# A change to a kernel

A Trainium2 kernel in raw Bass. Each change is traced through the code before it is run; then its result is given, and at the end why.

## The inputs

From the reference program:

~~~python
D_MODEL = 1024
BATCH = 1
SEQ = 256
DEPTH = 2
CHUNK = 64
HG_HEADS = 4
HG_DK = 128
HG_W = HG_HEADS * HG_DK
RET_HEADS = 4
RET_DK = 128
RET_DV = 256
RET_QK = RET_HEADS * RET_DK
RET_V = RET_HEADS * RET_DV
ML_HEADS = 4
ML_DK = 128
ML_DV = 256
ML_QK = ML_HEADS * ML_DK
ML_V = ML_HEADS * ML_DV
CONV_W = 4
D_FF = 4 * D_MODEL
EPS = 1e-6
GATE_CAP = 15.0
ROPE_BASE = 10000.0
N_EVEN = (DEPTH + 1) // 2
N_ODD = DEPTH // 2
EVEN_IN = 4 * HG_W + 2 * RET_QK + 2 * RET_V
EVEN_OUT = HG_W + RET_V
ODD_IN = 2 * ML_QK + 2 * ML_V + 2 * ML_HEADS
DEPTH_2 = 1
N_HEADS_ATTN = 8
HEAD_DIM = 64
ATTN_WIDTH = N_HEADS_ATTN * HEAD_DIM
MOBA_BLOCK = 256
MOBA_TOPK = 3
Q_CHUNK = 32
ROPE_THETA = 500000.0
ROT_DIM = HEAD_DIM // 4
CONV_WIDTH = 512
CONV_K = 3
N_BRANCH = 2
IN_COLS = 3 * ATTN_WIDTH + 3 * CONV_WIDTH + N_BRANCH * D_MODEL
N_GROUPS = 4
EXPERTS_PER_GROUP = 8
N_EXPERTS = N_GROUPS * EXPERTS_PER_GROUP
TOPK_IN_GROUP = 2
D_EXPERT = 512
MOE_BLOCK = 128
N_MOD = 6
def setup_inputs(seed=0):
    out = dict(first_inputs(seed))
    for name, value in second_inputs(seed + 1).items():
        if name != "x":
            out[name + "_2"] = value
    return out
def setup_inputs(seed=0):
    import zlib
    import numpy as np
    out = dict(_drawn_inputs(seed))
    spreads = {}
    factors = {'hg_lower_bound': 2.865,
     'od_conv_b': 6.742,
     'b_ada_2': 5.265,
     'g_norm1_2': 8.0,
     'g_norm2_2': 35.877,
     'g_q_2': 64.0,
     'g_k_2': 64.0,
     'conv_b_2': 64.0,
     'b_rg_2': 64.0,
     'b_re_2': 64.0,
     'w_pa_2': 3.709}
    for name, (base, spread) in spreads.items():
        noise = np.random.default_rng([zlib.crc32(name.encode()), seed]).standard_normal(out[name].shape)
        drawn = base * np.exp(spread * noise) if base else spread * noise
        out[name] = __import__('jax').numpy.asarray(drawn.astype(out[name].dtype))
    for name, factor in factors.items():
        out[name] = (out[name] * factor).astype(out[name].dtype)
    return out
~~~

## The kernel

This version passes the check below. Parts that the changes do not touch are left out, as marked.

~~~python
from contextlib import ExitStack
import numpy as np
import concourse.bass as bass
from concourse import mybir
F32 = mybir.dt.float32
ALU = mybir.AluOpType
ACT = mybir.ActivationFunctionType
AX = mybir.AxisListType
P = 128
T = 256
TT = T // P
D = 1024
KT = D // P
FF = 4096
EPS = 1e-6
NB = 512
# ... lines 17 to 21 left out
NE, NG, EG, DE = 32, 4, 8, 512
# ... lines 23 to 34 left out
B_MLP0 = B_EV_OUT + EV_OUT
B_OD_IN = B_MLP0 + MLP_B
B_OD_OUT = B_OD_IN + OD_IN
B_MLP1 = B_OD_OUT + OD_OUT
B_IN2 = B_MLP1 + MLP_B
B_PA = B_IN2 + 8
B_PB = B_IN2 + 10
B_IN2_AT = [B_IN2 + b for b in (0, 1, 2, 3, 4, 5, 6, 7, 9, 11)]
# ... lines 43 to 48 stand in the diff
C_PLACE = C_ONE + P
C_STEP = C_PLACE + 64
C_AHEAD = C_STEP + 8
C_TRI = C_AHEAD + 64
C_NEG = C_TRI + P
C_SEL = C_NEG + 3 * P
C_CS2 = C_SEL + 4 * P
C_KEEP = C_CS2 + 4 * 8
# ... lines 57 to 84 left out
QUADS = NE // GRP
# ... lines 86 to 121 left out
    half = 8
    inv = (500000.0 ** (-np.arange(0, 2 * half, 2, dtype=np.float32) / np.float32(2 * half))).astype(np.float32)
    ang = (pos[:, None] * inv[None, :]).astype(np.float32)
    for tt in range(TT):
# ... lines 126 to 147 left out
    for tt in range(TT):
# ... lines 149 to 151 left out
def block_program(nc, A, out):
    ctx = ExitStack()
    with ctx:
        sems = {}
        def sem(name):
            if name not in sems:
                sems[name] = ctx.enter_context(nc.semaphore(name))
            return sems[name]
# ... lines 160 to 163 left out
        X = sb("x_rows", P, TT, D)
        XA = sb("arena", P, TT * D + KT * T + AR_END)
        XH = XA[:, 0:TT * D + KT * T]
        XN = XH[:, 0:TT * D].rearrange("p (t n) -> p t n", t=TT)
        HT = XH[:, TT * D:TT * D + KT * T].rearrange("p (k t) -> p k t", k=KT)
# ... lines 169 to 173 left out
        CK = sb("constants", P, C_KEEP)
        GC = sb("g_cols", P, R_END)
        BC = sb("b_ada_cols", P, 48)
        MC = sb("mod_cols", P, 4, KT)
        GM = sb("gain_cols", P, 2, KT)
        ST = sb("stats", P, 256)
        HN = sb("head_gains", P, 128 + 256 + 256 + 128)
        RB = sb("router_bias", P, NG + NE)
        WR = sb("router_weights", P, KT, NG + NE)
        WG = sb("gate_weights", P, KT, 8)
        G4 = sb("gate_bias", 36, 4)
        PS = ctx.enter_context(nc.psum_tensor("PS", [P, 8, NB], F32))
# ... lines 186 to 239 left out
        AWH = [v.rearrange("p (k n) -> p k n", k=KT // ADA_PARTS)
# ... lines 241 to 280 left out
        MR = HT[:, 4:6, :].rearrange("p k t -> p (k t)")
        GY = PRF[:, 8 * K1:10 * K1].rearrange("p (t n) -> p t n", t=TT)
        YA1 = HT[:, 0:2, :].rearrange("p k t -> p (k t)")
        YSQ = [HT[:, 4:8, :].rearrange("p k t -> p (k t)"), PRF[:, 6 * K1:7 * K1]]
        CWC, SEL, RK = [HN[:, i * TT * NE:(i + 1) * TT * NE].rearrange("p (t e) -> p t e", t=TT) for i in range(3)]
        XG = X[:, 0, :].rearrange("p (k t) -> p k t", k=KT)
        SGU, HIDR = X[:, 1, 0:NB], X[:, 1, NB:D]
        HIDT = GA[:, 0, 0:NB].rearrange("p (k t) -> p k t", k=4)
        SWT = GA[:, 0, NB:NB + T]
        SEL1 = GA[:, 0, NB + T:D].rearrange("p (t e c) -> p t e c", t=TT, e=GRP)
# ... lines 291 to 296 stand in the diff
        ONE = CK[:, C_ONE:C_ONE + P]
        def colb(ap, n):
            return ap.unsqueeze(2).to_broadcast([P, ap.shape[1], n])
        def midb(ap, n):
            return ap.unsqueeze(1).to_broadcast([P, n, ap.shape[1]])
        def moe_slot(j):
            s = moe_block_slot(j)
            if s < WSLOTS:
# ... lines 305 to 326 left out
        def wn(s):
            return W[:, s, :].rearrange("p (k n) -> p k n", k=KT)
# ... lines 329 to 345 left out
        def small_loads(ld):
            ld("head_in", HN[:, 0:128], A["ev_hg_norm_g"][0].partition_broadcast(P))
            ld("head_in", HN[:, 128:384], A["ev_ret_norm_g"][0].partition_broadcast(P))
            ld("head_in", HN[:, 384:640], A["od_ml_norm_g"][0].partition_broadcast(P))
            ld("head_in", HN[:, 640:704], A["g_q_2"][0].partition_broadcast(P))
            ld("head_in", HN[:, 704:768], A["g_k_2"][0].partition_broadcast(P))
            ld("router_in", RB[:, 0:NG], A["b_rg_2"][0].partition_broadcast(P))
            ld("router_in", RB[:, NG:NG + NE], A["b_re_2"][0].partition_broadcast(P))
            ld("router_in", WR[:, :, 0:NG], A["w_rg_2"][0].rearrange("(p k) n -> p k n", p=P))
            ld("router_in", WR[:, :, NG:NG + NE], A["w_re_2"][0].rearrange("(p k) n -> p k n", p=P))
            ld("gate_in", WG[:, :, :], A["od_w_in"][0, :, 6 * NB:6 * NB + 8].rearrange("(k p) n -> p k n", p=P))
            ld("by_rows_in", BC[:, 24:40].rearrange("p (a k) -> p a k", a=2),
               A["b_ada_2"][0, 3 * D:5 * D].rearrange("(a p k) -> p a k", a=2, k=KT))
            ld("by_rows_in", BC[:, 40:48], A["g_norm2_2"][0].rearrange("(p k) -> p k", k=KT))
# ... lines 360 to 363 left out
        def _(sp):
            def load(b, src):
                s = slot_of(b)
                if b >= SLOTS:
                    sp.wait_ge(sem("block_used"), b - SLOTS + 1)
# ... lines 369 to 372 left out
            sp.dma_start(IDN, A["keep"][:, 0:P]).then_inc(sem("row0_in"), 16)
            sp.dma_start(X[:, 0, :], xv[:, 0, :]).then_inc(sem("x0_in"), 16)
            sp.dma_start(wn(0)[:, 0:4, :], first[:, 0:4, :]).then_inc(sem("first_low"), 16)
            sp.dma_start(X[:, 1, :], xv[:, 1, :]).then_inc(sem("x1_in"), 16)
            sp.dma_start(wn(0)[:, 4:8, :], first[:, 4:8, :]).then_inc(sem("slot0_full"), 16)
            def ld(name, dst, src):
                sp.dma_start(dst, src).then_inc(sem(name), 16)
# ... lines 380 to 401 left out
            def ada_load(l, i):
                n = ADA * ADA_PARTS * l + i
                if i >= len(AWH):
                    sp.wait_ge(sem("ada_free"), n - len(AWH) + 1)
                k = slice(i % ADA_PARTS * (KT // ADA_PARTS), (i % ADA_PARTS + 1) * (KT // ADA_PARTS))
                src = n_type(A["w_ada_2"][0], n // ADA_PARTS * NB)[:, k, :]
                sp.dma_start(AWH[i % len(AWH)], src).then_inc(sem(f"ada{i % len(AWH)}_full"), 16)
# ... lines 409 to 436 left out
            def slot_free(j, before):
                sp.wait_ge(sem("block_used"), before + (B_MOE + (j - NSLOT) // GRP * GRP + GRP))
            def last_load(x, half):
                e, at = NE - GRP + x, slice(half * NB, (half + 1) * NB)
                src = w2f[e * DE:(e + 1) * DE].rearrange("(p k) n -> p k n", p=P)
                dst = moe_slot(MOE_BLOCKS - GRP + x).rearrange("p (k n) -> p k n", k=4)
                sp.dma_start(dst[:, :, at], src[:, :, at]).then_inc(sem(f"last{half}_full"), 16)
            def round_loads(first, before, r):
                for j in range(first, NSLOT):
                    expert_load(j)
                for i, piece in enumerate(PIECES_OF_FIRST):
                    if i < 2:
                        sp.wait_ge(sem("first_rows"), 2 * r + 1 + i)
# ... lines 450 to 461 left out
            sp.wait_ge(sem("block_used"), B_PB + 1)
            expert_load(1)
            expert_load(2)
            sp.wait_ge(sem("block_used"), B_IN2_AT[9] + 1)
            expert_load(3)
            expert_load(4)
            sp.wait_ge(sem("part_sum"), len(SEVEN))
            expert_load(5)
            sp.wait_ge(sem("merged"), 2)
            expert_load(6)
            sp.wait_ge(sem("mg_T"), 3)
            expert_load(7)
# ... lines 474 to 480 stand in the diff
            sp.dma_start(EARLY_ROWS[1], early[:, 1, :]).then_inc(sem("early_full"), 16)
            sp.dma_start(PRF[:, 2 * BW:2 * BW + 2 * D].rearrange("p (k n) -> p k n", k=2), early[:, 2:4, :])\
              .then_inc(sem("early_full"), 16)
            round_loads(NSLOT, 0, 0)
            n_rounds = rounds(sp)
            with sp.If(n_rounds > 1):
                with sp.Fori(1, n_rounds) as r:
                    sp.wait_ge(sem("block_used"), r * MOE_BLOCKS + B_MOE)
                    round_loads(0, r * MOE_BLOCKS, r)
            out_v = out[0].rearrange("(t p) n -> p t n", p=P)
            for half in range(2):
                at = slice(half * NB, (half + 1) * NB)
                for tt in range(TT):
                    if half and tt:
                        sp.wait_ge(sem("x_final1"), 1)
                    else:
                        sp.wait_ge(sem("x_final0"), 2 * half + tt + 1)
                    sp.dma_start(out_v[:, tt, at], X[:, tt, at]).then_inc(sem("out_stored"), 16)
            sp.wait_ge(sem("out_stored"), 64)
        @block.gpsimd
        def _(pool):
            powers = [0]
            def power(a, b, n, name, count):
                powers[0] += 1
                pool.wait_ge(sem(name), count)
                nc.gpsimd.tensor_scalar(ST[:, a:b], ST[:, a:b], 1.0 / n, EPS, ALU.mult, ALU.add)\
                    .then_inc(sem("mean_ready"), 1)
                pool.wait_ge(sem("mean_ready"), powers[0])
                nc.gpsimd.tensor_tensor(ST[:, a:b], ST[:, a:b], ST[:, 192:192 + b - a], ALU.pow)\
                    .then_inc(sem("rstd_ready"), 1)
            def mean_power(at, other, name, count):
                powers[0] += 1
                pool.wait_ge(sem(name), count)
# ... lines 514 to 516 left out
                pool.wait_ge(sem("mean_ready"), powers[0])
                nc.gpsimd.tensor_tensor(ST[:, at:at + 1], ST[:, at:at + 1], ST[:, 192:193], ALU.pow)\
                    .then_inc(sem("rstd_ready"), 1)
# ... lines 520 to 527 left out
            def gains(r, name, count):
                pool.wait_ge(sem(name), count)
# ... lines 530 to 532 left out
            nc.gpsimd.memset(HT[:, 0, :], 1.0).then_inc(sem("filled"), 1)
# ... lines 534 to 547 left out
            for tt in range(TT):
                cos = midb(MX[:, M_CS + tt * 64:M_CS + tt * 64 + 64], 8)
                sin = midb(MX[:, M_CS + 128 + tt * 64:M_CS + 128 + tt * 64 + 64], 8)
# ... lines 551 to 557 left out
            pool.sem_inc(sem("rope_done"), 1)
# ... lines 559 to 562 left out
            gains(1, "res_done", 1)
            seam_powers(2)
            for tt in range(TT):
                power(16 + 4 * tt, 20 + 4 * tt, RV_D, "mix_sq", tt + 3)
            gains(2, "mix_T", 10)
            seam_powers(3)
            gains(3, "res_done", 3)
            seam_powers(4)
# ... lines 571 to 576 stand in the diff
            def quad(bank, srcs):
                for j, s in enumerate(srcs):
                    last = nc.tensor.transpose(PS[:, bank, j * P:(j + 1) * P], s, IDN)
                return last
            def tile_transposes(n, tt):
                for half in range(2):
                    pe.wait_ge(sem("xn_ready"), 4 * n + 2 * tt + half + 1)
                    quad(4 + 2 * tt + half, [XN[:, tt, (4 * half + j) * P:(4 * half + j + 1) * P] for j in range(4)])\
                        .then_inc(sem("xT_ready"), 1)
            def keep_warm(bank, n):
                for _ in range(n):
                    mm(PS[:, bank, :], IDN, CK[:, 0:NB], start=True, stop=True)
            def open_rows(tt, halves=(0, 1)):
                for half in halves:
                    mm(PS[:, 2 * tt + half, :], IDN, X[:, tt, half * NB:(half + 1) * NB],
                       start=True, stop=False, skip_group_check=True)
            def columns_ready(norm, tt, k):
                if norm >= 4:
                    pe.wait_ge(sem(("hT_ready", "hT_high")[k // 4]),
                               (20, 0)[k // 4] + 8 * (norm - 4) + 4 * tt + k % 4 + 1)
                elif k in ((0, 2, 4), (0, 4))[tt]:
                    pe.wait_ge(sem("hT_ready"), 5 * norm + (k // 2 + 1, k // 4 + 4)[tt])
            proj_n = [0]
            def proj_block(b, norm=None, behind=None):
# ... lines 601 to 607 left out
                for tt in range(TT):
                    for k in range(KT):
                        if norm is not None:
                            columns_ready(norm, tt, k)
                        if norm is not None and tt == 0 and k == (6 if norm else 5):
                            tile_transposes(norm, 1)
                        if n == 0 and tt == 0 and k == 4:
                            pe.wait_ge(sem("slot0_full"), 16)
                        last = mm(PS[:, 2 * (n % 2) + tt, :], HT[:, k, tt * P:(tt + 1) * P], wn(s)[:, k, :],
                                  start=(k == 0), stop=(k == KT - 1))
# ... lines 618 to 621 left out
            def first_cols(b, norm):
# ... lines 623 to 628 left out
                for tt in range(TT):
                    for j in range(4):
                        if tt == 0 and j == 3:
                            tile_transposes(norm, 1)
                        for k in range(KT):
                            if j == 0:
                                columns_ready(norm, tt, k)
# ... lines 636 to 638 left out
                            last = mm(PS[:, 2 * (n % 2) + j // 2, at:at + P], wn(s)[:, k, j * P:(j + 1) * P],
# ... lines 640 to 643 left out
            def seven_block(b, behind_first=None, ahead_of_last=None):
# ... lines 645 to 651 left out
                def product(at, lhs, rhs, first):
                    for k in range(4):
                        last = mm(at, lhs[:, k, :], rhs[:, k, :], start=(first and k == 0), stop=(k == 3),
                                  skip_group_check=not first)
# ... lines 656 to 660 left out
                product(x, HT[:, 0:4, 0:P], b11, True).then_inc(sem("proj_part"), 1)
# ... lines 662 to 671 left out
                product(z, HT[:, 4:8, 0:P], b21, True).then_inc(sem("proj_part"), 1)
# ... lines 673 to 676 left out
                product(x, HT[:, 4:8, P:T], t4, False).then_inc(sem("block_used"), 1)
                proj_n[0] += 1
            def seven_cols(b, ahead_of_last=None):
# ... lines 680 to 696 left out
                product(x, b11, HT[:, 0:4, 0:P], True).then_inc(sem("proj_part"), 1)
# ... lines 698 to 705 left out
                product(z, b21, HT[:, 4:8, 0:P], True).then_inc(sem("proj_part"), 1)
# ... lines 707 to 710 left out
                product(x, t4, HT[:, 4:8, P:T], False).then_inc(sem("block_used"), 1)
                proj_n[0] += 1
            def seven_out(b, lhs):
# ... lines 714 to 718 left out
                def product(at, rows, cols, first):
                    for k in range(2):
                        last = mm(at, rows[:, k, :], cols[:, k, :], start=(first and k == 0), stop=(k == 1),
                                  skip_group_check=not first)
# ... lines 723 to 757 left out
            def row_modulation(l, j):
                if j == 0:
                    pe.wait_ge(sem("y_rows"), 3 * l + 2)
                mm(PS[:, 2 + j, :], ONE, AC[:, 4 + j, :], start=True, stop=True).then_inc(sem("mod_rows"), 1)
            def out_block(b, lhs, k0, first, last_k, tile1=(), between=None):
# ... lines 763 to 773 left out
                for name, count in tile1:
                    pe.wait_ge(sem(name), count)
# ... lines 776 to 793 left out
            nc.tensor.transpose(PS[:, 0, 0:8], ROWS[0:8, 0:P], IDN[0:8, 0:8]).then_inc(sem("cols_ready"), 1)
# ... lines 795 to 908 left out
            def seven_up(l, g):
# ... lines 910 to 926 left out
                product(x, b11, HT[:, 0:4, 0:P], True).then_inc(sem("proj_part"), 1)
# ... lines 928 to 937 left out
                product(z, b21, HT[:, 4:8, 0:P], True).then_inc(sem("proj_part"), 1)
                pe.wait_ge(sem("part_read"), 4 * m + 4)
                pe.wait_ge(sem("col_sums"), 3 * m + 3)
                product(x, t4, HT[:, 4:8, P:T], False).then_inc(sem("block_used"), 1)
# ... lines 942 to 1040 left out
            for q in range(4):
                tt, half = q // 2, q % 2
                quad(4 + q, [PR[:, tt, (4 * half + j) * P:(4 * half + j + 1) * P] for j in range(4)])\
# ... lines 1044 to 1046 left out
            def logits(h):
# ... lines 1048 to 1051 left out
                mm(PS[:, bank, 0:P], T2[pr, h // 2, 0:P], T2[pr, 4 + h // 2, 0:P], start=True, stop=True)
                mm(PS[:, bank, P:3 * P], T2[pr, h // 2, P:T], T2[pr, 4 + h // 2, 0:T], start=True, stop=True)\
# ... lines 1054 to 1060 left out
            for q in range(6):
                if q >= 4:
                    pe.wait_ge(sem("at_pT"), q - 3)
                quad(4 + q % 4, [flat[:, 4 * q + j, :] for j in range(4)]).then_inc(sem("at_pT_raw"), 1)
            seven_block(B_IN2_AT[6])
            pe.wait_ge(sem("at_pT"), 6)
            for tt in range(TT):
                for h in range(AH):
                    o = PS[:, 6 + tt, h * AD:(h + 1) * AD]
                    v = slice(1024 + h * AD, 1024 + (h + 1) * AD)
                    for st in range(tt + 1):
                        last = mm(o, APT[:, 3 * h + tt + st, :], PR[:, st, v], start=(st == 0), stop=(st == tt))
            last.then_inc(sem("mix_out"), 1)
            pe.wait_ge(sem("u_ready"), 1)
            for tt in range(TT):
                quad(4 + tt, [PR[:, tt, 1536 + j * P:1536 + (j + 1) * P] for j in range(4)])\
# ... lines 1077 to 1080 left out
            for tt in range(TT):
                quad(4 + tt, [YA[:, tt, j * P:(j + 1) * P] for j in range(4)]).then_inc(sem("ya_T_raw"), 1)
            for tt in range(TT):
                quad(6 + tt, [PR[:, tt, 2048 + j * P:2048 + (j + 1) * P] for j in range(4)])\
# ... lines 1085 to 1089 left out
            seven_out(B_PB, YBT)
            def merged_T(half):
                pe.wait_ge(sem("merged"), half + 1)
                for tt in range(TT):
                    c = 3072 + half * NB
                    quad(4 + 2 * tt + half, [PR[:, tt, c + j * P:c + (j + 1) * P] for j in range(4)])\
                        .then_inc(sem("mg_T_raw"), 1)
# ... lines 1097 to 1125 stand in the diff
                          **when)
            counted(PS[:, 4, 0:P], CK[:, C_CAU:C_CAU + P], 0, start=True, stop=True)
            counted(PS[:, 4, P:2 * P], ONE, 0, start=True, stop=False)
            counted(PS[:, 4, P:2 * P], CK[:, C_CAU:C_CAU + P], 1, start=False, stop=True)\
                .then_inc(sem("places_raw"), 1)
            counted(PS[:, 5, 0:P], ONE, 0, start=True, stop=False)
            counted(PS[:, 5, 0:P], ONE, 1, start=False, stop=True).then_inc(sem("places_raw"), 1)
            mm(PS[:, 7, 0:P], IDN, CK[:, 0:P], start=True, stop=True)
            def gather(dts=range(KT)):
                for dt in dts:
                    for tt in range(TT):
                        last = mm(PS[:, 6 + dt // 4, (dt % 4) * P:(dt % 4 + 1) * P], XN[:, tt, dt * P:(dt + 1) * P],
# ... lines 1138 to 1140 left out
            def scatter(half, last_quad=False, at=slice(0, NB), done=True):
                for tt in range(TT):
                    last = mm(PS[:, 2 * tt + half, at], SWT[:, tt * P:(tt + 1) * P],
                              YSB[:, half * NB:(half + 1) * NB][:, at],
                              start=False, stop=last_quad, skip_group_check=True)
                    if last_quad and done:
                        last.then_inc(sem(("moe_half0", "moe_right0", "moe_half0", "moe_right1")[2 * tt + half]), 1)
            def quad_of_experts(q, r, first_round):
# ... lines 1149 to 1159 left out
                for kind in range(2):
# ... lines 1161 to 1163 left out
                    for k in range(KT):
                        if kind == 0:
                            pe.wait_ge(sem(("ex_xg0", "ex_xg1")[k // 4]), 4 * n + k % 4 + 1)
                        for x in range(GRP):
                            w = moe_slot(q * QB + kind * GRP + x).rearrange("p (k n) -> p k n", k=KT)
                            last = mm(PS[CAP * x:CAP * (x + 1), 4 + kind, :], XG[:, k, CAP * x:CAP * (x + 1)],
                                      w[:, k, :], start=(k == 0), stop=(k == KT - 1), tile_position=(0, CAP * x))
                        if q == 0 and kind == 0 and k in (1, 3):
                            last.then_inc(sem("first_rows"), 1)
                        if q == 0 and kind == 0 and k == 1:
                            gather(range(5, KT))
# ... lines 1175 to 1181 left out
                for j in range(4):
                    last = nc.tensor.transpose(PS[:, 4, j * P:(j + 1) * P], HIDR[:, j * P:(j + 1) * P], IDN)
                last.then_inc(sem("ex_T"), 1)
                pe.wait_ge(sem("ex_weights"), n + 1)
                for tt in range(TT):
                    last = nc.tensor.transpose(PS[:, 5, tt * P:(tt + 1) * P],
                                               SELW[:, tt, :, :].rearrange("p e c -> p (e c)"), IDN)
# ... lines 1189 to 1195 left out
                for half in range(2):
                    if last_quad:
                        if half:
# ... lines 1199 to 1201 left out
                            keep_warm(4, 1)
# ... lines 1203 to 1206 left out
                    for bank, col, width in parts:
                        for kk in range(4):
                            for x in range(GRP):
# ... lines 1210 to 1212 left out
                                last = mm(PS[CAP * x:CAP * (x + 1), bank, 0:width],
                                          HIDT[:, kk, CAP * x:CAP * (x + 1)],
                                          w[:, half * NB + col:half * NB + col + width], start=(kk == 0),
                                          stop=(kk == 3), tile_position=(0, CAP * x))
                        if bank == 7 and last_quad:
                            last.then_inc(sem("ex_quarter"), 1)
                    if half == 0:
# ... lines 1220 to 1225 stand in the diff
                    quad_of_experts(q, r, first_round)
                pe.wait_ge(sem("ex_y1"), (r + 1) * (QUADS + 1) - 1)
                scatter(1, True, slice(0, T), done=False)
                pe.wait_ge(sem("ex_y1"), (r + 1) * (QUADS + 1))
                scatter(1, True, slice(T, NB))
            expert_round(0, True)
            n_rounds = rounds(pe)
# ... lines 1233 to 1236 left out
        def _(act):
            a = nc.scalar.activation
            chain = [0]
            def link(ins):
                chain[0] += 1
                ins.then_inc(sem("act_step"), 1)
                act.wait_ge(sem("act_step"), chain[0])
            n_proj = [0]
            def evac(cols, func, scale=1.0):
# ... lines 1246 to 1248 left out
                a(PR[:, :, cols:cols + NB], src, func, scale=scale).then_inc(sem("proj_taken"), 1)
# ... lines 1250 to 1262 left out
            def part(b, i):
# ... lines 1264 to 1267 left out
                a(part_rows(b)[:, at:at + T], src, ACT.Copy).then_inc(sem("part_read"), 1)
# ... lines 1269 to 1271 left out
            def out_part(b, i):
                m = SEVEN.index(b)
                act.wait_ge(sem("proj_part"), 5 * m + i + 1)
                a(out_parts()[(0, 2, 1, 3)[i]], PS[:, 6 if i == 1 else 4, :], ACT.Copy).then_inc(sem("part_read"), 1)
            def finish(b, cols, func=ACT.Copy, scale=1.0):
# ... lines 1277 to 1279 left out
                last = a(PR[:, 1, cols:cols + T], PS[:, 2 * (n % 2), 0:T], func, scale=scale)
                if func != ACT.Copy or scale != 1.0:
                    top, low = PR[:, 0, cols:cols + NB], PR[:, 1, cols + T:cols + NB]
                    a(top, top, func, scale=scale)
                    last = a(low, low, func, scale=scale)
# ... lines 1285 to 1302 left out
            def stream_square(n, i):
                tt, at, to = PIECES[i]
                act.wait_ge(sem("x_new"), 3 * (n - 1) + i + 1)
                a(XN[:, tt, at], X[:, tt, at], ACT.Square, scale=D ** -0.5, accum_out=ST[:, to:to + 1])\
                    .then_inc(sem("x_sq"), 1)
            nc.scalar.dma_start(ROWS[0:8, 0:P], ROW_LOADS[0][2]).then_inc(sem("row0_in"), 16)
            act.wait_ge(sem("x0_in"), 16)
            a(XN[:, 0, :], X[:, 0, :], ACT.Square, scale=D ** -0.5, accum_out=ST[:, 0:1]).then_inc(sem("x_sq"), 1)
            act.wait_ge(sem("cols_ready"), 1)
            a(GC[:, 0:8], PS[:, 0, 0:8], ACT.Copy).then_inc(sem("cols_taken"), 1)
# ... lines 1313 to 1337 left out
            a(BC[:, 0:24], PS[:, 5, 0:24], ACT.Copy).then_inc(sem("cols_taken"), 1)
# ... lines 1339 to 1372 left out
            a(S01, PS[:, 4, :].rearrange("p (h t) -> p h t", h=4), ACT.Copy).then_inc(sem("hg_s01"), 1)
# ... lines 1374 to 1380 left out
            for q in range(4):
                tt, half = q // 2, q % 2
                act.wait_ge(sem("ret_T_raw"), q + 1)
                a(RT[:, 4 * half:4 * half + 4, tt * P:(tt + 1) * P],
                  PS[:, 4 + half, :].rearrange("p (h t) -> p h t", h=4), ACT.Copy).then_inc(sem("ret_T"), 1)
            parts(B_EV_IN + 9)
            finish(B_EV_IN + 9, 9 * NB, ACT.Silu)
            def high_half(n, tt):
                act.wait_ge(sem("gm_ready"), n - 3)
                act.wait_ge(sem("xT_ready"), 4 * n + 2 * tt + 2)
                for k in range(4, KT):
                    a(HT[:, k, tt * P:(tt + 1) * P], PS[:, 5 + 2 * tt, (k - 4) * P:(k - 3) * P],
                      ACT.Identity, bias=MC[:, 2 * (n - 4), k:k + 1], scale=GM[:, n - 4, k:k + 1])\
                        .then_inc(sem("hT_high"), 1)
            def shifted_norm(n):
                for tt in range(TT):
                    high_half(n, tt)
            n_mix = [0]
            def mix_evac(quads):
                for bank, tt, _, tile0 in quads:
                    n_mix[0] += 1
                    act.wait_ge(sem("mix_T_raw"), n_mix[0])
                    a(YT[:, tile0:tile0 + 4, tt * P:(tt + 1) * P],
                      PS[:, bank, :].rearrange("p (h t) -> p h t", h=4), ACT.Copy).then_inc(sem("mix_T"), 1)
# ... lines 1405 to 1407 left out
            def mlp(l, base):
# ... lines 1409 to 1432 left out
                sums, rows = PS[:, 7, :], MR
                if l:
                    sums = sums.rearrange("q (p k) -> q k p", k=KT)
                    rows = rows.rearrange("q (k p) -> q k p", k=KT)
                a(rows, sums, ACT.Copy).then_inc(sem("mod_step"), 1)
                act.wait_ge(sem("y_part"), 6 * l + 1)
                a(YA1, PS[:, 0, :], ACT.Copy).then_inc(sem("y_p1"), 1)
            def mixer_square(n):
                act.wait_ge(sem("y_done"), n)
                a(XN[:, 0, :].rearrange("p (a b) -> p a b", a=2), PS[:, 0:2, :], ACT.Square,
                  scale=D ** -0.5, accum_out=ST[:, 2:3]).then_inc(sem("y_sq"), 1)
# ... lines 1444 to 1477 left out
            a(GR[:, 0, :], PS[0:4, 7, 0:T], ACT.Tanh, bias=G4[0:4, 2:3], scale=1.0 / GCAP).then_inc(sem("g_tanh"), 1)
            act.wait_ge(sem("g_tanh"), 2)
            act.sem_inc(sem("gates_taken"), 1)
# ... lines 1481 to 1489 left out
            a(GR[:, 6, :], GR[:, 5, :], ACT.Exp, scale=-1.0).then_inc(sem("gates_done"), 1)
# ... lines 1491 to 1496 left out
            a(HBW, HBW, ACT.Exp, scale=-1.0).then_inc(sem("wexp"), 1)
# ... lines 1498 to 1528 left out
            for q in range(4):
                tt, half = q // 2, q % 2
                act.wait_ge(sem("qk_T_raw"), q + 1)
                a(T2[:, 4 * half:4 * half + 4, tt * P:(tt + 1) * P],
                  PS[:, 4 + q, :].rearrange("p (h t) -> p h t", h=4), ACT.Copy).then_inc(sem("qk_T"), 1)
# ... lines 1534 to 1536 left out
            def logit_exps(h):
                a(AS[:, h, 0:P], AS[:, h, 0:P], ACT.Exp, bias=ST[:, 32 + h:33 + h], scale=AD ** -0.5,
                  accum_out=ST[:, 48 + h:49 + h]).then_inc(sem("at_exp"), 1)
                a(AS[:, h, P:3 * P], AS[:, h, P:3 * P], ACT.Exp, bias=ST[:, 40 + h:41 + h], scale=AD ** -0.5,
# ... lines 1541 to 1554 left out
            for q in range(6):
                act.wait_ge(sem("at_pT_raw"), q + 1)
                a(APT[:, 4 * q:4 * q + 4, :], PS[:, 4 + q % 4, :].rearrange("p (h t) -> p h t", h=4), ACT.Copy)\
                    .then_inc(sem("at_pT"), 1)
            parts(IN[6])
            for tt in range(TT):
                act.wait_ge(sem("u_T_raw"), tt + 1)
                a(UTv[:, :, 2 + tt * P:2 + (tt + 1) * P], PS[:, 4 + tt, :].rearrange("p (h t) -> p h t", h=4),
                  ACT.Copy).then_inc(sem("u_T"), 1)
# ... lines 1564 to 1568 left out
            for tt in range(TT):
                act.wait_ge(sem("ya_T_raw"), tt + 1)
                a(YAT[:, :, tt * P:(tt + 1) * P], PS[:, 4 + tt, :].rearrange("p (h t) -> p h t", h=4), ACT.Copy)\
                    .then_inc(sem("ya_T"), 1)
            for tt in range(TT):
                act.wait_ge(sem("u_T_raw"), tt + 3)
                a(BGT[:, :, tt * P:(tt + 1) * P], PS[:, 6 + tt, :].rearrange("p (h t) -> p h t", h=4), ACT.Copy)\
# ... lines 1576 to 1583 left out
            out_part(B_PB, 2)
            out_part(B_PB, 3)
            parts(IN[9])
            for half in range(2):
                if half:
                    finish(IN[9], 9 * NB, ACT.Sigmoid)
                for tt in range(TT):
                    act.wait_ge(sem("mg_T_raw"), 2 * half + tt + 1)
# ... lines 1592 to 1600 stand in the diff
                    a(XG[:, k, :], PS[:, 6, k * P:(k + 1) * P], ACT.Identity, bias=MC[:, 2, k:k + 1],
                      scale=GM[:, 1, k:k + 1]).then_inc(sem("ex_xg0"), 1)
            def quad_of_experts(n, last_quad):
                act.wait_ge(sem("block_used"), n * QB + (B_MOE + GRP))
                a(SGU, PS[:, 4, :], ACT.Silu).then_inc(sem("ex_silu"), 1)
                act.wait_ge(sem("ex_T"), n + 1)
                a(HIDT, PS[:, 4, :].rearrange("p (k t) -> p k t", k=4), ACT.Copy).then_inc(sem("ex_hT"), 1)
                if not last_quad:
# ... lines 1609 to 1625 left out
            for tt in range(TT):
                a(X[:, tt, 0:NB], PS[:, 2 * tt, :], ACT.Copy).then_inc(sem("x_final0"), 1)
            act.wait_ge(sem("moe_right0"), n_rounds)
            a(X[:, 0, NB:D], PS[:, 1, :], ACT.Copy).then_inc(sem("x_final0"), 1)
        @block.vector
        def _(dve):
            v = nc.vector
            chain = [0]
            def link(ins):
                chain[0] += 1
                ins.then_inc(sem("dve_step"), 1)
                dve.wait_ge(sem("dve_step"), chain[0])
            def tell(ins, name, value):
                ins.then_inc(sem(name), 1)
                dve.wait_ge(sem(name), value)
            rstd_n = [0]
            def rstd():
                rstd_n[0] += 1
                dve.wait_ge(sem("rstd_ready"), rstd_n[0])
            norm_n = [0]
            def scaled_by_rows(tt):
                rstd()
                rows = X[:, tt, :].rearrange("t (p k) -> t k p", k=KT)
                for half in range(2):
                    v.tensor_scalar(XN[:, tt, half * NB:(half + 1) * NB].rearrange("t (k p) -> t k p", k=4),
                                    rows[:, 4 * half:4 * half + 4, :], ST[:, tt:tt + 1], None, ALU.mult)\
                        .then_inc(sem("xn_ready"), 1)
            def scaled_rows(tt):
                rstd()
                for at in (slice(0, NB), slice(NB, D)):
                    v.tensor_scalar(XN[:, tt, at], X[:, tt, at], ST[:, tt:tt + 1], None, ALU.mult)\
                        .then_inc(sem("xn_ready"), 1)
            def transposed(tt, gain, shift=None):
                n = norm_n[0]
                if n < 2 and tt == 0:
                    dve.wait_ge(sem("cols_taken"), n + 1)
                for half in range(2):
                    q = 2 * tt + half
                    dst = HT[:, 4 * half:4 * half + 4, tt * P:(tt + 1) * P]
                    src = PS[:, 4 + q, :].rearrange("p (k t) -> p k t", k=4)
                    if shift is None:
                        dve.wait_ge(sem("xT_ready"), 4 * n + q + 1)
                        if q == 0:
                            v.tensor_tensor(dst[:, 0:2, :], src[:, 0:2, :], colb(gain[:, 0:2], P), ALU.mult)\
                                .then_inc(sem("hT_ready"), 1)
                            v.tensor_tensor(dst[:, 2:4, :], src[:, 2:4, :], colb(gain[:, 2:4], P), ALU.mult)\
                                .then_inc(sem("hT_ready"), 1)
                        else:
                            v.tensor_tensor(dst, src, colb(gain[:, 4 * half:4 * half + 4], P), ALU.mult)\
                                .then_inc(sem("hT_ready"), 1)
                    elif half == 0:
                        dve.wait_ge(sem("xT_ready"), 4 * n + q + 1)
                        for j in range(4):
                            v.tensor_scalar(dst[:, j, :], src[:, j, :], gain[:, j:j + 1], shift[:, j:j + 1],
                                            ALU.mult, ALU.add).then_inc(sem("hT_ready"), 1)
                if tt:
                    norm_n[0] += 1
            LEFT, RIGHT = slice(0, NB), slice(NB, D)
            def scaled(r, tt, at, count):
                if r % 2:
                    link(v.tensor_tensor(GY[:, tt, at], XN[:, tt, at], GB[:, at], ALU.mult))
                else:
                    dve.wait_ge(sem("y_sq"), 3 * r + count)
# ... lines 1689 to 1693 left out
            def second_added(r):
# ... lines 1695 to 1697 left out
                dve.sem_inc(sem("res_done"), 1)
# ... lines 1699 to 1710 left out
            def row_halves(b):
                a11, a12, a21, a22 = HT[:, 0:4, 0:P], HT[:, 4:8, 0:P], HT[:, 0:4, P:T], HT[:, 4:8, P:T]
                s1, s2, s3, s4 = row_sums(b)
                if b < B_IN2:
                    dve.wait_ge(sem("hT_ready"), 5 * norm_n[0])
                else:
                    dve.wait_ge(sem("hT_ready"), 20 + 4 * TT)
                    dve.wait_ge(sem("hT_high"), 4 * TT)
# ... lines 1719 to 1787 left out
            def head_norm(src, sq, groups, width, g, gate, tmp, name, value, gate_at=None):
                v.tensor_reduce(ST[:, 16:16 + groups], sq, AX.X, ALU.add).then_inc(sem("sums_ready"), 1)
# ... lines 1790 to 1798 left out
                dve.sem_inc(sem(name), 1)
# ... lines 1800 to 1957 left out
            def ada_sums(l, i):
# ... lines 1959 to 1967 left out
                dve.sem_inc(sem("ada_free"), 1)
# ... lines 1969 to 2058 left out
            dve.sem_inc(sem("conv_done"), 1)
# ... lines 2060 to 2068 left out
            dve.sem_inc(sem("wexp_in"), 1)
# ... lines 2070 to 2141 left out
            dve.sem_inc(sem("qk_ready"), 1)
# ... lines 2143 to 2149 left out
            for h in range(AH):
# ... lines 2151 to 2153 left out
                if h % 4 == 3:
                    hs = slice(h - 3, h + 1)
                    top = ST[:, 32:48].rearrange("p (a h) -> p a h", a=2)[:, :, hs]
                    link(v.tensor_reduce(top[:, 0, :], AS[:, hs, 0:P], AX.X, ALU.max))
                    link(v.tensor_reduce(top[:, 1, :], AS[:, hs, P:3 * P], AX.X, ALU.max))
                    tell(v.tensor_scalar(top, top, -(AD ** -0.5), None, ALU.mult), "at_max", h // 4 + 1)
# ... lines 2160 to 2164 left out
            tell(v.tensor_tensor(PR[:, :, 1536:2048], PR[:, :, 1536:2048], PR[:, :, 2560:3072], ALU.mult),
# ... lines 2166 to 2172 left out
            tell(v.tensor_tensor(YA.rearrange("p t (h d) -> p (t h) d", h=AH),
                                 PS[:, 6:8, :].rearrange("p b (h d) -> p (b h) d", h=AH),
                                 colb(ST[:, 48:64], AD), ALU.mult), "ya_ready", 1)
# ... lines 2176 to 2200 left out
            dve.sem_inc(sem("pa_taken"), 1)
# ... lines 2202 to 2208 left out
            for half in range(2):
                if half:
                    part_sums(IN[9], 9 * NB)
                dve.wait_ge(sem("proj_taken"), E0 + 9 + half)
                for tt in range(TT):
                    link(v.tensor_tensor(gb[half][:, tt, :], gb[half][:, tt, :], sums[half][tt], ALU.mult))
                tell(v.tensor_tensor(ga[half], ga[half], gb[half], ALU.add), "merged", half + 1)
            def gated_residual(i, tt, at, name, count):
                dve.wait_ge(sem(name), count)
# ... lines 2218 to 2236 stand in the diff
                at += 128
                flat = scratch[:, at:at + a * b * c]
                if c == 1:
                    return flat.rearrange("p (a b) -> p a b", a=a)
                return flat.rearrange("p (a b c) -> p a b c", a=a, b=b)
            def ranks(x, width, at):
                other = x.unsqueeze(2).to_broadcast([P, TT, width, width])
                own = x.unsqueeze(3).to_broadcast([P, TT, width, width])
                ahead = CK[:, C_AHEAD:C_AHEAD + 64].rearrange("p (a b) -> p a b", a=8)[:, 0:width, 0:width]
# ... lines 2246 to 2249 left out
                link(v.tensor_reduce(rank, by, AX.X, ALU.add))
                return rank
            hg = st(0, TT, NG)
            link(v.tensor_scalar(hg, ranks(gl, NG, 16), 0.5, None, ALU.is_lt))
            sel = st(64, TT, EG, NG)
            link(v.tensor_tensor(sel, el.rearrange("p t g e -> p t e g"),
                                 hg.unsqueeze(2).to_broadcast([P, TT, EG, NG]), ALU.mult))
            le = st(128, TT, EG)
            link(v.tensor_reduce(le, sel, AX.X, ALU.add))
# ... lines 2259 to 2261 left out
            def by_expert(x):
                return x.unsqueeze(2).to_broadcast([P, TT, NG, EG])
            of_group = hg.unsqueeze(3).to_broadcast([P, TT, NG, EG])
            def table(t):
                return t.rearrange("p t (g e) -> p t g e", g=NG)
            tell(v.tensor_tensor(table(SEL), of_group, by_expert(both), ALU.mult), "chosen", 1)
            link(v.tensor_reduce(ST[:, 64:66], gl, AX.X, ALU.max))
            tell(v.tensor_tensor(ST[:, 72:80].rearrange("p (t g) -> p t g", t=TT), gl, colb(ST[:, 64:66], NG),
                                 ALU.subtract), "r_rows", 1)
            PLACE = CK[:, C_PLACE:C_PLACE + CAP].unsqueeze(1).unsqueeze(1).to_broadcast([P, TT, GRP, CAP])
# ... lines 2272 to 2276 left out
            link(v.tensor_tensor(RK, PS[:, 4, 0:2 * P].rearrange("p (t e) -> p t e", t=TT)[:, :, 0:NE], SEL, ALU.mult))
            places(0)
            dve.wait_ge(sem("places_raw"), 2)
            link(v.tensor_reduce(ST[:, 0:1], PS[:, 5, 0:NE], AX.X, ALU.max))
            link(v.tensor_reduce(ST[:, 66:68], le, AX.X, ALU.max))
            link(v.tensor_scalar(h1, rank, 0.5, None, ALU.is_lt))
            link(v.scalar_tensor_tensor(le, h1, -BIG, le, ALU.mult, ALU.add))
            link(v.tensor_reduce(ST[:, 68:70], le, AX.X, ALU.max))
            tell(v.tensor_tensor(ST[:, 96:98], ST[:, 68:70], ST[:, 66:68], ALU.subtract), "r_rows", 2)
            link(v.tensor_tensor(h2, both, h1, ALU.subtract))
            def take_gather(n):
                dve.wait_ge(sem("ex_gather"), n * 2 + 2)
                for k in range(4):
                    v.tensor_scalar(XG[:, 4 + k, :], PS[:, 7, k * P:(k + 1) * P], GM[:, 1, 4 + k:5 + k],
                                    MC[:, 2, 4 + k:5 + k], ALU.mult, ALU.add).then_inc(sem("ex_xg1"), 1)
            take_gather(0)
            dve.wait_ge(sem("r_exp"), 2)
            link(v.tensor_reduce(ST[:, 100:102], ST[:, 80:88].rearrange("p (t g) -> p t g", t=TT), AX.X, ALU.add))
# ... lines 2295 to 2336 left out
            dve.sem_inc(sem("rounds"), 1)
# ... lines 2338 to 2351 left out
            v.tensor_copy(X[:, 1, NB:D], PS[:, 3, :]).then_inc(sem("x_final1"), 1)
# ... lines 2353 to 2371 left out
~~~

## The check

Each version is built for the chip and then run in the instruction-level simulator with its race detector on. The run must end, and the outputs must be finite and agree with the reference within bounds. A version can fail by a data race, a semaphore race, a deadlock, NaN or inf, wrong values, a read of memory that it has not written, or a refusal by the build. The simulator fills memory that was never written with NaN and refuses most reads of bytes that still belong to an earlier tile.

## Change 1, to the kernel above

~~~diff
--- before.py
+++ after.py
@@ -43,6 +43,7 @@
 B_WO = B_IN2 + IN2 + PA + PB
 B_MOE = B_WO + WO
 ADA = 6
+RSTD_OF_LAST_NORM = 26
 C_ID = 0
 C_CAU = C_ID + P
 C_ONE = C_CAU + P
@@ -291,6 +292,7 @@
         SELW = HN[:, 512:768].rearrange("p (t e c) -> p t e c", t=TT, e=GRP)
         YSB = PRF[:, 2 * BW:2 * BW + D]
         EARLY_ROWS = {1: CK[:, C_TRI:C_TRI + D], 2: YSB, 3: PRF[:, 2 * BW + D:2 * BW + 2 * D]}
+        SHIFT = HN[:, 512:512 + NG + NE]
         RNDS = sb_i("rounds", P, 1)
         CS = ST[:, 104:112]
         IDN = CK[:, C_ID:C_ID + P]
@@ -474,7 +476,7 @@
             for c in range(2):
                 sp.wait_ge(sem("block_used"), B_WO + c + 1)
                 expert_load(8 + c)
-            sp.wait_ge(sem("router_raw"), 1)
+            sp.wait_ge(sem("router_raw"), 3)
             expert_load(10)
             sp.wait_ge(sem("mg_T"), 4)
             early = w2f[(GRP - 1) * DE:GRP * DE].rearrange("(p k) n -> p k n", p=P)
@@ -571,6 +573,7 @@
             for tt in range(TT):
                 power(128 + 16 * tt, 144 + 16 * tt, AD, "sums_ready", 3 + tt)
             norm_powers(5)
+            assert powers[0] == RSTD_OF_LAST_NORM
         @block.tensor
         def _(pe):
             mm = nc.tensor.matmul
@@ -1097,29 +1100,37 @@
             seven_block(B_IN2_AT[9], ahead_of_last=lambda: merged_T(0))
             for half in range(2):
                 pe.wait_ge(sem("mg_T"), 2 * half + 1)
+                if half:
+                    pe.wait_ge(sem("router_folded"), 1)
+                    mm(PS[:, 4, 0:NG + NE], ONE, SHIFT, start=True, stop=True).then_inc(sem("router_raw"), 1)
                 out_block(B_WO + half, MT, 4 * half, half == 0, half == 1,
                           tile1=[("mg_T", 2 * half + 2), ("proj_taken", E0 + IN2)],
                           between=None if half else lambda: merged_T(1))
-            def router(tt):
-                for i, k in enumerate((0, 4, 1, 5, 2, 6, 3, 7)):
-                    columns_ready(5, tt, k)
-                    last = mm(PS[:, 2, tt * 64:tt * 64 + NG + NE], HT[:, k, tt * P:(tt + 1) * P], WR[:, k, :],
-                              start=(i == 0), stop=(i == KT - 1), skip_group_check=True)
-                return last
-            tile_transposes(5, 0)
+            def row_transposes(tt, half):
+                rows = X[:, tt, :].rearrange("t (p k) -> t k p", k=KT)
+                quad(4 + 2 * tt + half, [rows[:, 4 * half + j, :] for j in range(4)]).then_inc(sem("xT_ready"), 1)
+            def router(tt, half):
+                name, count = (("hT_high", 9), ("hT_high", 10), ("hT_ready", 29), ("hT_high", 11))[2 * tt + half]
+                pe.wait_ge(sem(name), count)
+                for k in range(4 * half, 4 * half + 4):
+                    last = mm(PS[:, 4 + tt, 0:NG + NE], HT[:, k, tt * P:(tt + 1) * P], WR[:, k, :],
+                              start=(k == 0), stop=(k == KT - 1))
+                if half:
+                    last.then_inc(sem("router_raw"), 1)
+            pe.wait_ge(sem("router_folded"), 2)
             pe.wait_ge(sem("x_new"), 13)
+            row_transposes(0, 0)
+            row_transposes(0, 1)
+            router(0, 0)
+            pe.wait_ge(sem("x_new"), 15)
+            row_transposes(1, 0)
+            row_transposes(1, 1)
+            router(0, 1)
+            router(1, 0)
+            router(1, 1)
             open_rows(0)
-            pe.wait_ge(sem("router_in"), 64)
-            pe.wait_ge(sem("x_new"), 14)
-            router(0)
-            tile_transposes(5, 1)
-            router(1).then_inc(sem("router_raw"), 1)
-            pe.wait_ge(sem("x_new"), 15)
-            open_rows(1, (1,))
-            pe.wait_ge(sem("router_taken"), 1)
-            open_rows(1, (0,))
-            keep_warm(5, 1)
-            mm(PS[:, 5, 0:384], IDN, CK[:, 0:384], start=True, stop=True)
+            open_rows(1)
+            keep_warm(6, 2)
             pe.wait_ge(sem("chosen"), 1)
             def counted(at, lhs, tt, **when):
                 return mm(at.rearrange("p (a e) -> p a e", e=NE), lhs, SEL[:, tt, :].unsqueeze(1).to_broadcast([P, 4, NE]),
@@ -1220,6 +1231,7 @@
                         last.then_inc(sem("ex_y_raw"), 1)
                 last.then_inc(sem("block_used"), GRP)
             def expert_round(r, first_round):
+                pe.wait_ge(sem("xn_ready"), 24)
                 pe.wait_ge(sem("ex_places"), r * QUADS + 1)
                 gather(range(5))
                 for q in range(QUADS):
@@ -1592,9 +1604,20 @@
                     a(MT[:, 4 * half:4 * half + 4, tt * P:(tt + 1) * P],
                       PS[:, 4 + 2 * tt + half, :].rearrange("p (h t) -> p h t", h=4), ACT.Copy)\
                         .then_inc(sem("mg_T"), 1)
-            for i in range(3):
-                stream_square(5, i)
-            shifted_norm(5)
+            stream_square(5, 0)
+            stream_square(5, 1)
+            for half in range(2):
+                act.wait_ge(sem("xT_ready"), 21 + half)
+                a(HT[:, 4 * half:4 * half + 4, 0:P], PS[:, 4 + half, :].rearrange("p (k t) -> p k t", k=4), ACT.Copy)\
+                    .then_inc(sem("hT_high"), 1)
+            stream_square(5, 2)
+            act.wait_ge(sem("xT_ready"), 24)
+            a(HT[:, 4:8, P:T], PS[:, 7, :].rearrange("p (k t) -> p k t", k=4), ACT.Copy).then_inc(sem("hT_high"), 1)
+            act.wait_ge(sem("rstd_ready"), RSTD_OF_LAST_NORM)
+            rows = X[:, 1, :].rearrange("t (p k) -> t k p", k=KT)
+            for half in range(2):
+                a(XN[:, 1, half * NB:(half + 1) * NB].rearrange("t (k p) -> t k p", k=4),
+                  rows[:, 4 * half:4 * half + 4, :], ACT.Copy, scale=ST[:, 1:2]).then_inc(sem("xn_ready"), 1)
             def take_gather(n):
                 act.wait_ge(sem("ex_gather"), n * 2 + 1)
                 for k in range(4):
@@ -2218,19 +2241,28 @@
                 y = PS[:, 2 * tt:2 * tt + 2, :].rearrange("p a b -> p (a b)")[:, at]
                 link(v.tensor_tensor(XN[:, tt, at], y, GA[:, 0, at], ALU.mult))
                 tell(v.tensor_tensor(X[:, tt, at], X[:, tt, at], XN[:, tt, at], ALU.add), "x_new", 13 + i)
+            scratch = HN[:, 192:768]
+            dve.wait_ge(sem("router_in"), 64)
+            shifted = scratch[:, 0:KT * (NG + NE)].rearrange("p (k n) -> p k n", k=KT)
+            link(v.tensor_tensor(shifted, WR[:, :, :], colb(MC[:, 2, :], NG + NE), ALU.mult))
+            tell(v.tensor_reduce(SHIFT, shifted.rearrange("p k n -> p n k"), AX.X, ALU.add), "router_folded", 1)
+            v.tensor_tensor(WR[:, :, :], WR[:, :, :], colb(GM[:, 1, :], NG + NE), ALU.mult)
+            dve.wait_ge(sem("router_raw"), 1)
+            tell(v.tensor_tensor(RB[:, :], RB[:, :], PS[:, 4, 0:NG + NE], ALU.add), "router_folded", 2)
             gated_residual(0, 0, slice(0, D), "y_done", 5)
             gated_residual(1, 1, LEFT, "y_done", 6)
             scaled_by_rows(0)
             gated_residual(2, 1, RIGHT, "block_used", B_WO + WO)
-            transposed(0, GM[:, 1, :], MC[:, 2, :])
-            scaled_by_rows(1)
-            transposed(1, GM[:, 1, :], MC[:, 2, :])
-            dve.wait_ge(sem("router_raw"), 1)
-            scratch = HN[:, 192:768]
+            dve.wait_ge(sem("xT_ready"), 23)
+            v.tensor_copy(HT[:, 0:4, P:T], PS[:, 6, :].rearrange("p (k t) -> p k t", k=4)).then_inc(sem("hT_ready"), 1)
             L = scratch[:, 0:TT * (NG + NE)].rearrange("p (t n) -> p t n", t=TT)
-            link(v.tensor_tensor(L, PS[:, 2, 0:128].rearrange("p (t n) -> p t n", t=2)[:, :, 0:NG + NE],
-                                 midb(RB[:, :], TT), ALU.add))
-            dve.sem_inc(sem("router_taken"), 1)
+            for tt in range(TT):
+                if tt:
+                    rstd()
+                dve.wait_ge(sem("router_raw"), tt + 2)
+                last = v.scalar_tensor_tensor(L[:, tt, :], PS[:, 4 + tt, 0:NG + NE], ST[:, tt:tt + 1], RB[:, :],
+                                              ALU.mult, ALU.add)
+            link(last)
             gl = L[:, :, 0:NG]
             el = L[:, :, NG:NG + NE].rearrange("p t (g e) -> p t g e", g=NG)
             def st(at, a, b, c=1):
~~~

### Trace

1. The hunks, in diff order.
 - `RSTD_OF_LAST_NORM = 26`.
 - `SHIFT` names HN[512:548].
 - SP waits for `router_raw` 3 instead of 1 before `expert_load(10)`.
 - Pool gains an assert on `powers[0]`.
 - PE adds a ones-matmul into bank 4 before the second WO block. It transposes raw X into banks 4 to 7, accumulates the router in banks 4 and 5, and opens banks 0 to 3 afterwards.
 - `expert_round` waits for `xn_ready` 24.
 - ACT interleaves squares, three-quarters of the HT copies, and the scaling of XN tile 1.
 - DVE folds shift and gain into RB and WR, copies one HT quarter, and forms L with a per-row scale.

2. Is the algebra the same? The old column was `x*rstd*gain + shift`, dotted with WR, plus RB. The new one is rstd·(x·(gain·WR)) + (RB + Σ shift·WR). `shifted` is [P,8,36], reduced over k through "p k n -> p n k" to [P,36]. ONE is the stationary operand, so the matmul sums over 128 partitions and puts the sum on every row. `scalar_tensor_tensor(..., ST[:, tt:tt+1], RB, mult, add)` gives PS·rstd + RB. WR is loaded "(p k) n", and `row_transposes` takes `t (p k) -> t k p`, so row p of column k is feature 8p+k on both sides. The algebra holds.

3. Does the HN scratch overlap anything live? `scratch` is HN[192:768]. `shifted` takes 8·36 = 288 columns, HN[192:480], and SHIFT is HN[512:548], so they are disjoint. L later reuses HN[192:264], after the reduce that read `shifted` was waited for by `tell`. SELW (512 to 768) is filled after routing, and PE's read of SHIFT ended at `router_raw` 1, which DVE waits for. The head gains there served head norms that precede `merged` 2 on DVE.

4. Are WR and RB complete when used? `dve.wait_ge(sem("router_in"), 64)` covers four loads of 16 before either is touched. The read of WR into `shifted` is linked before the in-place product. That product carries no increment, but the RB add behind it raises `router_folded` to 2; the Trainium skill calls the VectorE queue strict FIFO ("PSUM — Partial Sum Buffer"), and no later DVE instruction reads WR. PE waits for 2 before any router matmul.

5. Are MC[:,2] and GM[:,1] ready at the fold? Their producer is in left-out lines. The old DVE `transposed(..., shift)` read both with no `gm_ready` wait, while ACT's `high_half` had one, which fits production on DVE. Between `merged` and the fold no DVE line was removed. ACT's later `take_gather` lost its `gm_ready` 2 wait but follows `ex_gather`, which follows PE's wait on DVE's `router_folded`.

6. Bank 4 for the ones-matmul: `merged_T(0)` wrote banks 4 and 6, and `merged_T(1)` banks 5 and 7. ACT raises `mg_T` to 1, 2, 3, 4 for banks 4, 6, 5, 7. PE has passed `mg_T` 3, so bank 4 is drained. DVE's RB read ends at `router_folded` 2, and `row_transposes(0, 0)` comes after that. Bank 7 is covered by `tile1` with `mg_T` 4. The y banks read by `gated_residual` are 0 to 3. The body of `out_block` is partly left out and is not guessed at.

7. `xT_ready` after norms 0 to 4 is 5·4 = 20. The new quads give 21 (bank 4), 22 (5), 23 (6), 24 (7). ACT waits for 21 and 22 and reads banks 4 and 5; DVE waits for 23 and reads bank 6; ACT waits for 24 and reads bank 7. Each reader has its own bank.

8. HT counts: `hT_high` was 4·2 = 8 after norm 4, and becomes 9, 10, 11. `hT_ready` was 20 + 8 = 28, and becomes 29. The router table indexes (0,0)→high 9, (0,1)→high 10, (1,0)→ready 29, (1,1)→high 11. Router(0,0) writes bank 4 after count 9, so ACT has finished reading it. Router(1,0) writes bank 5 after PE passed 10. The transposes between the two halves of tile 0 touch only banks 6 and 7; the Trainium skill ("PSUM — Partial Sum Buffer") confines the clearing of bits to the written bank, so bank 4 keeps its group. `start` falls at k 0 only and `stop` at k 7.

9. Could the queues block one another? ACT's second square needs `x_new` 14; DVE gives that before it asks for `rstd_ready`, and the first square already lets Pool proceed. ACT's copies need PE after `x_new` 13. The third square needs 15, which DVE gives after y_done 6, scaling tile 0, and the last WO block. PE's router(0,0) needs ACT 9, then `x_new` 15. DVE then waits for xT 23, gives 29, and waits for `router_raw` 2 and 3. PE reaches both. At the fold, PE waits for `router_folded` 1, DVE answers without needing the second WO block, and then waits for `router_raw` 1. There is no cycle.

10. Is `xn_ready` ambiguous with two producers? DVE raises it to 21 and 22, ACT adds two. The only new wait is 24, which needs all four; the waits for 21 to 24 in `tile_transposes(5, …)` are gone. ACT adds its two after xT 24, long past earlier waits.

11. XN and X lifetimes. Square 0 writes XN tile 0 before `x_sq`, then Pool, then DVE rescales it. XN tile 1 is last squared by ACT and then rewritten by ACT after `rstd_ready` 26. X tile 0 becomes XG only after `ex_gather`, itself after `xn_ready` 24 and the opened rows. X tile 1 is first overwritten by ACT's own SGU, and HIDR belongs to the later expert stage. The max goes to ST[:,0:1], not to the ST[:,1:2] that ACT reads.

12. Does 26 match? Most Pool lines are left out, so the total cannot be formed. The last call before the assert is `norm_powers(5)`, and the assert itself ties the value to the final count. ACT.Copy with a [P,1] scale is a scale operand of the kind the Trainium skill ("ScalarE: Activation LUTs") allows.

13. Remaining pieces. SP's `router_raw` 3 is the end of router(1,1), the last HT read, matching fold + two tiles. `keep_warm(6, 2)` reads CK[0:512], below C_TRI = 520, where early rows may land. Bank 6 was drained at `hT_ready` 29. `counted` writes banks 4 and 5 after `chosen`, later on DVE than both L reads. In later rounds the wait for 24 is already met.

14. Weighing: no printed line gives an unordered pair or a wrong count. The riskiest new access is the gather's read of XN tile 1, now written by ACT, closed by `pe.wait_ge(sem("xn_ready"), 24)`. Residual doubt lies in the unseen power count and the GM producer. The forecast is that the version passes.

Verdict before the run: it passes the check (chance of passing: 83 in 100).

### Result

The version passed the check. It also gave the right result on a Trainium2 chip.

## Why change 1 passed

A near version failed with a data race:

~~~text
RaceCondition: Single-core race (core 0)
WRITE(x_rows) without proper synchronization with prior op READ(x_rows) which is PE instruction #2521, but this WRITE is only synchronized with PE instructions through #2512.
Prior Instruction I-4025 :  PE Matmult wait:S[x_new]>=14 out=[dt.float32@PS_set+3072:[[4096, 128], [1, 128]]] in=[dt.float32@constants_set:[[1576, 128], [1, 128]], dt.float32@x_rows_set+1024:[[2048, 128], [8, 128]]] start_tensor_calc=True stop_tensor_calc=True is_transpose=True tile_size=(128, 128) tile_position=(0, 0) 
[cut]
~~~

From that version to this one (the hunks that bear on the fault; 2 others are left out):

~~~diff
--- before.py
+++ after.py
@@ -1110,23 +1110,24 @@
                 rows = X[:, tt, :].rearrange("t (p k) -> t k p", k=KT)
                 quad(4 + 2 * tt + half, [rows[:, 4 * half + j, :] for j in range(4)]).then_inc(sem("xT_ready"), 1)
-            def router(tt):
-                for k in range(KT):
-                    if k % 4 == 0:
-                        pe.wait_ge(sem(("hT_high", "hT_ready")[tt]), (9, 29)[tt] + k // 4)
+            def router(tt, half):
+                name, count = (("hT_high", 9), ("hT_high", 10), ("hT_ready", 29), ("hT_high", 11))[2 * tt + half]
+                pe.wait_ge(sem(name), count)
+                for k in range(4 * half, 4 * half + 4):
                     last = mm(PS[:, 4 + tt, 0:NG + NE], HT[:, k, tt * P:(tt + 1) * P], WR[:, k, :],
                               start=(k == 0), stop=(k == KT - 1))
-                last.then_inc(sem("router_raw"), 1)
+                if half:
+                    last.then_inc(sem("router_raw"), 1)
             pe.wait_ge(sem("router_folded"), 2)
             pe.wait_ge(sem("x_new"), 13)
             row_transposes(0, 0)
             row_transposes(0, 1)
-            pe.wait_ge(sem("x_new"), 14)
+            router(0, 0)
+            pe.wait_ge(sem("x_new"), 15)
             row_transposes(1, 0)
-            open_rows(0, (0,))
-            pe.wait_ge(sem("x_new"), 15)
             row_transposes(1, 1)
-            router(0)
-            router(1)
-            open_rows(0, (1,))
+            router(0, 1)
+            router(1, 0)
+            router(1, 1)
+            open_rows(0)
             open_rows(1)
             keep_warm(6, 2)
~~~

The place that could most easily have broken is the transpose of raw `X`. `row_transposes` views a row as `"t (p k) -> t k p"`, so each source takes 128 columns in steps of 8 and runs through both halves of its tile. Tile 1 is finished in two pieces: `gated_residual(1, 1, LEFT, ...)` raises `x_new` to 14 and `gated_residual(2, 1, RIGHT, ...)` to 15. Even quad (1, 0) reads the right half, so the line that keeps it right is `pe.wait_ge(sem("x_new"), 15)` before `row_transposes(1, 0)`.

The near version waited only for 14 there. Its message names the read and the tensor written, not the writer: a PE transpose with `wait:S[x_new]>=14`, input `x_rows_set+1024` with step 8 and count 128, output `PS_set+3072` (bank 6), against an unsynchronised WRITE of `x_rows`. By the printed code that write is the vector engine's right-half add: it waits on PE only for `block_used` of the last WO block, which PE raises before its transposes, so nothing made it wait for PE #2521. The old kernel transposed scaled `XN`, with `scaled_by_rows(1)` issued after the third piece, so its transposes never touched a half-finished `X`.

The deciding rule, that a strided view needs every piece of its tile, comes from the code; the message confirms the early read and that the unordered write is to `X`. The counts 9, 10, 29, 11 and `xT_ready` 21 to 24 also hold.

The trace in hindsight. The forecast was right. Step 14 decided it, on the counts of steps 6 to 10. Step 2 had the strided view and step 9 the wait for 15, but neither joined them: why 14 would be too early for `row_transposes(1, 0)` was never asked, and step 14 named the gather's read as riskiest instead. Steps 5 and 12 rested on left-out lines (the `GM` and `MC` producer, the Pool power calls), as did step 3 on earlier uses of `HN`. The build and the run settle the assert on 26 and show no race over the gains. Step 4 drew completion of the `WR` product from queue order; the simulator and chip passes support the outcome.

To carry over. When transposes are moved from a scaled copy to the residual rows themselves, check which columns the strided view spans, and make the wait cover the last piece of the tile that is still updated in place.
